# A change to a kernel

A Trainium2 kernel in raw Bass. Each change is traced through the code before it is run; then its result is given, and at the end why.

## The inputs

From the reference program:

~~~python
D_MODEL = 1024
BATCH = 1
SEQ = 256
DEPTH = 1
N_MIXERS = 3
N_LAYERS_A = len(range(0, DEPTH, N_MIXERS))
N_LAYERS_B = len(range(1, DEPTH, N_MIXERS))
N_LAYERS_C = len(range(2, DEPTH, N_MIXERS))
RMS_EPS = 1e-6
N_MOD = 6
FFN_HIDDEN = -(-8 * D_MODEL // (3 * 256)) * 256
NSA_HEAD_DIM = 64
NSA_HEADS = D_MODEL // NSA_HEAD_DIM
NSA_KV_GROUPS = 4
NSA_HEADS_PER_GROUP = NSA_HEADS // NSA_KV_GROUPS
CMP_LEN = 32
CMP_STRIDE = 16
CMP_HIDDEN = 2 * NSA_HEAD_DIM
SEL_LEN = 64
SEL_TOPK = 16
WINDOW = 512
NSA_Q_BLOCK = SEL_LEN
NSA_SCALE = NSA_HEAD_DIM ** -0.5
SEL_BIG = 1e9
NSA_IN = NSA_HEADS * NSA_HEAD_DIM + 6 * NSA_KV_GROUPS * NSA_HEAD_DIM + 3 * NSA_HEADS
RWKV_HEAD_DIM = 64
RWKV_HEADS = D_MODEL // RWKV_HEAD_DIM
DECAY_LORA = 64
AAA_LORA = 64
GATE_LORA = 128
RWKV_GN_EPS = 64e-5
POOL_WINDOWS = (2, 4, 8, 16)
POOL_GROUPS = len(POOL_WINDOWS)
POOL_GROUP_DIM = D_MODEL // POOL_GROUPS
kernel_name = "hybrid_nsa_rwkv7_pool_adaln_trunk"
~~~

The reference program's inputs, by name, type and shape:

~~~text
x: float32 [1, 256, 1024]
c: float32 [1, 1024]
ada_w: float32 [1, 1024, 6144]
ada_b: float32 [1, 6144]
norm_mix_w: float32 [1, 1024]
norm_ffn_w: float32 [1, 1024]
ffn_w_gate: float32 [1, 1024, 2816]
ffn_w_up: float32 [1, 1024, 2816]
ffn_w_down: float32 [1, 2816, 1024]
nsa_w_in: float32 [1, 1024, 2608]
nsa_cmp_pos: float32 [1, 2, 32, 64]
nsa_cmp_w1: float32 [1, 2, 2048, 128]
nsa_cmp_w2: float32 [1, 2, 128, 64]
nsa_qk_norm: float32 [1, 4, 64]
nsa_w_out: float32 [1, 1024, 1024]
rwkv_mu: float32 [0, 6, 1024]
rwkv_w_rkv: float32 [0, 3, 1024, 1024]
rwkv_w0: float32 [0, 1024]
rwkv_wd_a: float32 [0, 1024, 64]
rwkv_wd_b: float32 [0, 64, 1024]
rwkv_a0: float32 [0, 1024]
rwkv_wa_a: float32 [0, 1024, 64]
rwkv_wa_b: float32 [0, 64, 1024]
rwkv_wg_a: float32 [0, 1024, 128]
rwkv_wg_b: float32 [0, 128, 1024]
rwkv_k_k: float32 [0, 1024]
rwkv_k_a: float32 [0, 1024]
rwkv_r_k: float32 [0, 16, 64]
rwkv_ln_w: float32 [0, 1024]
rwkv_ln_b: float32 [0, 1024]
rwkv_w_out: float32 [0, 1024, 1024]
pool_w: float32 [0, 4, 256, 256]
pool_b: float32 [0, 1024]
pool_scale: float32 [0, 1024]
~~~

## The kernel

This version passes the check below. Parts that the changes do not touch are left out, as marked.

~~~python
from contextlib import ExitStack
import concourse.bass as bass
from concourse import mybir
F32 = mybir.dt.float32
F32R = mybir.dt.float32r
ALU = mybir.AluOpType
ACT = mybir.ActivationFunctionType
AX_X = mybir.AxisListType.X
P = 128
MASKED = 1e30
HUGE = 3e38
EPS = 1e-6
# ... lines 13 to 19 left out
def trunk_kernel(nc, x, c, ada_w, ada_b, norm_mix_w, norm_ffn_w, w_gate, w_up, w_down,
                 w_in, cmp_pos, cmp_w1, cmp_w2, qk_norm, w_out, out):
    _, SEQ, D = x.shape
    F = w_gate.shape[2]
    DK = qk_norm.shape[2]
    H = w_out.shape[1] // DK
    G = (w_in.shape[2] - H * DK - 3 * H) // (6 * DK)
    HG = H // G
    L = cmp_pos.shape[2]
    STRIDE = L // 2
    NC = (SEQ - L) // STRIDE + 1
    TT = SEQ // P
    KD = D // P
    NP = G // 2
    QD, KV = H * DK, G * DK
    NB = D // 512
    NJ = F // 256
    SCALE = float(DK) ** -0.5
    assert TT == 2 and KD == 8 and NP == 2 and DK == 64 and HG == 4 and L == 32 and F == NJ * 256
    HALF = 1024
    NRAW, NRING = 3, 6
    START = {"c": 0, "s": 4, "w": 8, "gates": 12, "q0": 14, "q1": 18, "out": 22}
    FFN0 = START["out"] + KD
    COLUMN = {"q0": 0, "q1": NP * HG * DK, "c": QD, "s": QD + 2 * KV, "w": QD + 4 * KV, "gates": QD + 6 * KV}
    NAT = {("s", 0): 0, ("s", 1): 1, ("w", 0): 2, ("w", 1): 3, ("q0", 0): 4, ("q0", 1): 5, ("q1", 0): 6, ("q1", 1): 7}
    ROOT = {use: n for n, use in enumerate(
        ["x", ("s", 0), ("s", 1), ("w", 0), ("w", 1), "kc", ("q0", 0), ("q0", 1), ("q1", 0), ("q1", 1),
         ("x2", 0), ("x2", 1)])}
    FIRST_BLOCK = ["G0", "U0", "G1", "U1", "D0"]
    BLOCK = ["G0", "U0", "D1", "G1", "U1", "D0"]
    def half_at(j, what):
        if isinstance(j, int) and j == 0:
            return FFN0 + FIRST_BLOCK.index(what)
        return FFN0 + 5 + 6 * (j - 1) + (0 if isinstance(j, int) and j == NJ else BLOCK.index(what))
    def slot_of(j, what):
        if isinstance(j, int):
            return half_at(j, what) % NRING
        return (FFN0 + 5 + BLOCK.index(what)) % NRING
# ... lines 58 to 83 stand in the diff
    T_AT = {use: n for n, use in enumerate(order)}
    with ExitStack() as ctx:
        def sem(name):
            return ctx.enter_context(nc.semaphore(name))
        base = (nc.sbuf_base + 31) // 32 * 32
        here = [base]
        def sized(shape):
            n = 4
            for s in shape[1:]:
                n *= s
            return (n + 31) // 32 * 32
        def at(name, shape, offset, dt=F32):
            return nc.alloc_sbuf_tensor_at(name, shape, dt, offset=offset)
        def sb(name, shape, dt=F32):
            offset = here[0]
            here[0] += sized(shape)
            return at(name, shape, offset, dt)
        def region(nbytes):
            offset = here[0]
            here[0] += nbytes
            return offset
        x_sb = sb("x_sb", [P, TT, D])
        raw = sb("raw", [P, NRAW, 2 * HALF])
        w_hi = sb("w_hi", [P, NRING, HALF], F32R)
        w_lo = sb("w_lo", [P, NRING, HALF], F32R)
        r_h = region(16384)
        h_hi = at("h_hi", [P, KD, SEQ], r_h, F32R)
        h_lo = at("h_lo", [P, KD, SEQ], r_h + 8192, F32R)
        pcT = at("pcT", [NC, 2, HG * P], r_h + 12288)
        ident = sb("ident", [P, P])
# ... lines 114 to 122 left out
        cw2 = sb("cw2", [P, 2, DK])
        qk_col = sb("qk_col", [P, 4])
        pos_col = sb("pos_col", [P, 2, STRIDE])
        norm_nat = sb("norm_nat", [8, 2, P])
        gates = sb("gates", [P, TT, 3 * H])
# ... lines 128 to 135 left out
        kcT = sb("kcT", [P, NP, 2, NC])
        kc_nat = sb("kc_nat", [G * NC, 2, DK])
        vc = sb("vc", [NC, G, DK])
        cmask = sb("cmask", [P, TT * HG, NC])
        cbias = sb("cbias", [P, NP, 2, TT * HG, NC])
        cprob = sb("cprob", [P, NP, 2 * TT * HG, NC])
        cstat = sb("cstat", [P, 4, 2 * TT * HG])
        cdist = sb("cdist", [P, TT, NC])
        kT = sb("kT", [P, NP, 2, SEQ])
# ... lines 145 to 150 left out
        qT = at("qT", [P, NP, TT, HG, P], r_qT)
# ... lines 152 to 169 left out
        blocks = at("blocks", [P, 2, STRIDE, G * NC], r_pt + 16384)
# ... lines 171 to 180 left out
        bank = [ctx.enter_context(nc.psum_tensor(f"bank{i}", [P, 512], F32)) for i in range(8)]
# ... lines 182 to 199 left out
        ada_used, rows_ready, mix_cols = sem("ada_used"), sem("rows_ready"), sem("mix_cols")
        hf_ready, hhi_ready, h_ready = sem("hf_ready"), sem("hhi_ready"), sem("h_ready")
        copied, squared, scaled = sem("copied"), sem("squared"), sem("scaled")
        gates_ready = sem("gates_ready")
        t_filled, t_drained = sem("t_filled"), sem("t_drained")
# ... lines 205 to 230 left out
        def width_of(n):
            return KD // 2 * 3 * H if START["gates"] <= n < START["q0"] else HALF
        block = ctx.enter_context(nc.Block())
        @block.sync
        def _(sp):
# ... lines 236 to 247 left out
            def small_loads(k):
# ... lines 249 to 256 left out
                if k == 1:
# ... lines 258 to 260 left out
                    sp.dma_start(cw2[:], cmp_w2[0].rearrange("v f d -> f v d")).then_inc(cw2_in, 16)
# ... lines 262 to 265 left out
            def load_in(name, part):
                u = START[name] // 2 + part
                free(u)
                if name == "gates":
# ... lines 270 to 272 left out
            def load_out(part):
# ... lines 274 to 276 left out
                v = w_out[0].rearrange("(r a i d) n -> r a d i n", r=NP, a=2, i=HG)
# ... lines 278 to 310 left out
            load_in("gates", 0)
# ... lines 312 to 318 left out
            for part in range(2):
                load_in("q1", part)
# ... lines 321 to 361 left out
        def _(gp):
# ... lines 363 to 370 left out
            g.memset(kcT[:], 0.0)
            link(g.memset(ident[:], 0.0))
            g.affine_select(out=ident[:], in_=ident[:], compare_op=ALU.not_equal, fill=1.0, base=0,
# ... lines 374 to 380 left out
            link(g.iota(cdist[:], pattern=[[P, TT], [-STRIDE, NC]], base=1 - L, channel_multiplier=1,
                        allow_small_or_imprecise_dtypes=True))
            for h in range(H):
                pr, a, i = h // (2 * HG), h // HG % 2, h % HG
                for tt in range(TT):
                    last = g.tensor_scalar(cbias[:, pr, a, tt * HG + i, :], cdist[:, tt, :], slope[h], 0.0, ALU.mult, ALU.add)
            link(last)
            link(g.memset(cmask[:], 1.0))
            g.affine_select(out=cmask[:].rearrange("p (t i) n -> p t i n", t=TT), in_=cmask[:].rearrange("p (t i) n -> p t i n", t=TT),
                            compare_op=ALU.is_ge, fill=0.0, base=1 - L, pattern=[[P, TT], [0, HG], [-STRIDE, NC]], channel_multiplier=1)
            for pr in range(NP):
                v = cbias[:, pr].rearrange("p a (t i) n -> p a t i n", t=TT)
                for a in range(2):
                    last = g.affine_select(out=v[:, a], in_=v[:, a], compare_op=ALU.is_ge, fill=MASKED, base=1 - L,
                                           pattern=[[P, TT], [0, HG], [-STRIDE, NC]], channel_multiplier=1)
            link(last)
            gp.wait_ge(ada_used, KD)
            link(g.iota(bias[:, H - 1, :], pattern=[[-1, 2 * P]], base=P, channel_multiplier=1,
                        allow_small_or_imprecise_dtypes=True))
            for h in range(H):
                last = g.tensor_scalar(bias[:, h, :], bias[:, H - 1, :], slope[h], 0.0, ALU.mult, ALU.add)
            link(last)
            for h in range(0, H, HG):
                last = g.affine_select(out=bias[:, h:h + HG, :], in_=bias[:, h:h + HG, :], compare_op=ALU.is_ge, fill=MASKED, base=P,
                                       pattern=[[0, HG], [-1, 2 * P]], channel_multiplier=1)
            last.then_inc(bias_ready, 1)
            root(("s", 0), G)
            root(("s", 1), G)
            root(("w", 0), G)
            root(("w", 1), G)
            root("kc", 1, G * NC)
            root(("q0", 0), 2 * HG)
            root(("q0", 1), 2 * HG)
            def normalise(m):
                n = P * (STEPS[m][1] + 1)
                gp.wait_ge(weight_ready, m + 1)
                for ab in range(4):
                    last = g.tensor_scalar(prob[:, m % 4, ab, 0:n], prob[:, m % 4, ab, 0:n], weight[:, m % 4, ab:ab + 1], 1.0,
# ... lines 419 to 425 stand in the diff
            root(("x2", 0), 1)
            root(("x2", 1), 1)
        @block.scalar
        def _(act):
            s = nc.scalar
            def load_bias(gr):
                for j in range(4):
                    b = 4 * gr + j
                    act.dma_start(ada_bias[32 * j:32 * j + 32, :],
                                  ada_b[0:1, 512 * b:512 * b + 512].to_broadcast([32, 512])).then_inc(bias_in[gr], 16)
            act.wait_ge(c_in, 16)
            s.activation(cols[:, C_ACT, :], cols[:, C_IN, :], ACT.Tanh, scale=0.5).then_inc(c_tanh, 1)
            n_own = [0]
            def hi(n):
                w = width_of(n)
                act.wait_ge(raw_in[unit_of(n) % NRAW], raw_target(n))
                if n >= NRING:
                    act.wait_ge(used, n - NRING + 1)
                s.activation(w_hi[:, n % NRING, 0:w], raw_half(n, w), ACT.Copy).then_inc(hi_done, 1)
            def raw_target(n):
                u = unit_of(n)
                return 16 * sum(2 if START["out"] // 2 <= v < FFN0 // 2 else 1 for v in range(u % NRAW, u + 1, NRAW))
            def hi_ffn(j, what):
                o = owner(j, what)
                slot = (FFN0 // 2 + "GUD".index(what[0])) % NRAW
                if what == "D1":
# ... lines 452 to 461 left out
            DONE = {name: START[name] + (2 if name == "gates" else 4) for name in START}
# ... lines 463 to 489 left out
            act.wait_ge(rows_ready, 1)
# ... lines 491 to 500 left out
            act.wait_ge(t_filled, T_AT["hid",] + 1)
            hid = bank[4 + T_AT["hid",] % 2][:, 0:128].rearrange("p (v n) -> p v n", v=2)[:, :, 0:G * NC]
            s.activation(gel_t[:], hid, ACT.Square).then_inc(gel_sq, 1)
# ... lines 504 to 510 left out
            act.wait_ge(used, DONE["gates"])
# ... lines 512 to 514 left out
            act.wait_ge(t_filled, T_AT["cw2",] + 1)
            kcb = bank[4 + T_AT["cw2",] % 2]
            s.activation(kc_nat[:, 0, :], kcb[0:G * NC, 0:DK], ACT.Square, accum_out=sums[0:G * NC, ROOT["kc"], 1:2]).then_inc(kc_sum, 1)
            for n in range(20, 22):
                hi(n)
            for tt in range(TT):
                square("q0", tt, tt, 512)
            act.wait_ge(rows_ready, 2)
            load_bias(2)
            def c_exp(pr):
                act.wait_ge(cs_ready, pr + 1)
                s.activation(cprob[:, pr], cprob[:, pr], ACT.Exp, scale=-1.0).then_inc(ce_ready, 1)
            def exps(m):
                n = P * (STEPS[m][1] + 1)
                for ab in range(4):
                    act.wait_ge(max_ready, 4 * m + ab + 1)
                    v = prob[:, m % 4, ab, 0:n]
                    s.activation(v, v, ACT.Exp, bias=negmax[:, m % 4, ab:ab + 1], scale=-1.0,
                                 accum_out=den[:, m % 4, ab:ab + 1]).then_inc(exp_ready, 1)
            def o_part(v):
                pr, tt = v // TT, v % TT
                act.wait_ge(pv_done, v + 1)
                s.activation(o_hi[:, tt, HG * pr:HG * pr + HG, :], bank[6][:, :].rearrange("p (i n) -> p i n", i=HG),
                             ACT.Copy).then_inc(ohi_ready, 1)
            for m in range(NS + LAG):
                if m - 1 in C_STEP:
                    c_exp(C_STEP.index(m - 1))
                if m < NS:
# ... lines 543 to 549 stand in the diff
                    o_part((m - LAG) // HG - 1)
            o_part(NP * TT - 1)
            for n in (28, 29):
                hi(n)
            for what in FIRST_BLOCK[0:2]:
                hi_ffn(0, what)
            def square_x(tt):
                for nb in range(NB):
                    act.wait_ge(x2_ready, tt * NB + nb + 1)
                    s.activation(xn[:, tt, nb * 512:nb * 512 + 512], x_sb[:, tt, nb * 512:nb * 512 + 512], ACT.Square,
                                 accum_out=sums[:, ROOT["x2", tt], 4 + nb:5 + nb]).then_inc(x2_squared, 1)
            def scale_x(tt, half):
                act.wait_ge(root_ready, ROOT["x2", tt] + 1)
                hs = slice(512 * half, 512 * half + 512)
                s.activation(xn[:, tt, hs], x_sb[:, tt, hs], ACT.Copy, scale=roots[:, ROOT["x2", tt], 0:1]).then_inc(xn2_act if half else xn2_ready, 1)
            def modulate_x(tt):
                ts = slice(tt * P, (tt + 1) * P)
                act.wait_ge(xn2T, 2 * tt + 2)
                for k in range(4, 8):
                    last = s.activation(h_f[:, k, ts], bank[4 + 2 * tt + 1][:, (k % 4) * P:(k % 4 + 1) * P], ACT.Identity,
                                        scale=cols[:, SC_FFN, k:k + 1], bias=cols[:, SH_FFN, k:k + 1])
                last.then_inc(own, 1)
            def hi_x(tt, half):
                ts = slice(tt * P, (tt + 1) * P)
                ks = slice(4 * half, 4 * half + 4)
                if half:
                    act.wait_ge(own, n_own[0] + tt + 1)
# ... lines 577 to 619 left out
        def _(ve):
# ... lines 621 to 626 left out
            def mean_eps(use, n, size, parts=P):
                v.tensor_scalar(sums[0:parts, ROOT[use], 0:n], sums[0:parts, ROOT[use], 0:n], 1.0 / size, EPS,
                                ALU.mult, ALU.add).then_inc(var_ready, 1)
            for t in range(TT):
                ve.wait_ge(x_in[t], 16)
                link(v.tensor_tensor_reduce(xn[:, t, :], x_sb[:, t, :], x_sb[:, t, :], 1.0, 0.0, ALU.mult, ALU.add,
# ... lines 633 to 635 left out
            link(v.tensor_scalar(cols[:, C_ACT, :], cols[:, C_ACT, :], 0.5, 0.5, ALU.mult, ALU.add))
            link(v.tensor_tensor(cols[:, C_ACT, :], cols[:, C_ACT, :], cols[:, C_IN, :], ALU.mult))
            v.tensor_copy(c_rep[:], spread(cols[:, C_ACT, :], 2, 32)).then_inc(c_ready, 1)
            ve.wait_ge(root_ready, ROOT["x"] + 1)
            for t in range(TT):
                v.tensor_scalar(xn[:, t, :], x_sb[:, t, :], roots[:, ROOT["x"], t:t + 1], None, ALU.mult).then_inc(xn_ready, 1)
# ... lines 642 to 644 left out
            v.tensor_scalar(qk_col[:, 0:1], pb[:, 16:17], -SCALE, None, ALU.mult)
            v.tensor_copy(qk_col[:, 1:4], pb[:, 17:20])
# ... lines 647 to 656 left out
            def rows_of(gr, bk):
                ve.wait_ge(ada_used, KD) if gr == 0 else ve.wait_ge(late_used, 16 * gr)
                ve.wait_ge(bias_in[gr], 64)
                v.tensor_tensor(rows[:, gr % 2, :], bank[bk][:, :], ada_bias[:], ALU.add).then_inc(rows_ready, 1)
# ... lines 661 to 667 left out
            v.scalar_tensor_tensor(out=as_rows(SC_MIX), in0=columns_in(pb, 2), scalar=1.0, in1=as_rows(W_MIX), op0=ALU.add, op1=ALU.mult).then_inc(cols_ready, 1)
            ve.wait_ge(cols_ready, 1)
            def modulate(i):
                for k in (2 * i, 2 * i + 1):
                    last = v.tensor_scalar(h_f[:, k, :], bank[i][:, (k % 2) * 256:(k % 2) * 256 + 256],
                                           cols[:, SC_MIX, k:k + 1], cols[:, SH_MIX, k:k + 1], ALU.mult, ALU.add)
# ... lines 674 to 688 left out
            def t_bank(*use):
                ve.wait_ge(t_filled, T_AT[use] + 1)
                return bank[4 + T_AT[use] % 2]
            def drained(*use, ins):
                ins.then_inc(t_drained, 1)
            def spread_blocks(tt, kv):
                b = t_bank("c", tt, kv)
# ... lines 696 to 705 left out
            def head_sums(name, tt, heads):
# ... lines 707 to 709 left out
                v.tensor_scalar(sums[:, ROOT[name, tt], 0:heads], sums[:, ROOT[name, tt], 0:heads], 1.0 / DK, EPS,
                                ALU.mult, ALU.add).then_inc(var_ready, 1)
            def head_scale(name, tt, dst, bk, heads):
# ... lines 713 to 716 left out
                if name[0] == "q":
                    v.tensor_tensor(dst.rearrange("p (i a d) -> p a i d", a=2, d=DK), bank[bk][:, :].rearrange("p (a i d) -> p a i d", a=2, d=DK),
                                    spread(r.rearrange("p (a i) -> p a i", a=2), 3, DK), ALU.mult).then_inc(scaled, 1)
                else:
                    v.tensor_tensor(dst.rearrange("p (h d) -> p h d", d=DK), bank[bk][:, 0:heads * DK].rearrange("p (h d) -> p h d", d=DK),
                                    spread(r, 2, DK), ALU.mult).then_inc(scaled, 1)
# ... lines 723 to 733 left out
            b = t_bank("hid")
            hid = b[:, 0:128].rearrange("p (v n) -> p v n", v=2)[:, :, 0:G * NC]
            ve.wait_ge(gel_sq, 1)
            link(v.tensor_scalar(gel_t[:], gel_t[:], GELU_A, 1.0, ALU.mult, ALU.add))
            v.tensor_tensor(gel_t[:], gel_t[:], hid, ALU.mult).then_inc(gel_in, 1)
            lo(15)
            ve.wait_ge(gel_tanh, 1)
            link(v.tensor_scalar(gel_t[:], gel_t[:], 0.5, 0.5, ALU.mult, ALU.add))
            v.tensor_tensor(gel[:], gel_t[:], hid, ALU.mult).then_inc(t_drained, 1)
# ... lines 743 to 745 left out
            for tt in range(TT):
                head_scale("w", tt, k_nat[:, tt, 1, :], 2 + tt, G)
            b = t_bank("gates")
            v.tensor_scalar(gates[:], b[:, 0:TT * 3 * H].rearrange("p (t n) -> p t n", t=TT), 0.5, 0.5, ALU.mult, ALU.add).then_inc(t_drained, 1)
            for tt in range(TT):
                b = t_bank("k", tt)
                for br in range(2):
                    last = v.tensor_scalar(kT[:, :, br, tt * P:(tt + 1) * P], b[:, br * 256:br * 256 + 256].rearrange("p (r n) -> p r n", r=NP),
                                           qk_col[:, 2 + br:3 + br], None, ALU.mult)
                last.then_inc(t_drained, 1)
                lo(17 + tt)
            lo(19)
            rows_of(1, 7)
            b = t_bank("cw2")
            ve.wait_ge(kc_sum, 1)
            v.tensor_copy(vc[:], b[0:NC, DK:DK + G * DK].rearrange("p (g d) -> p g d", g=G))
            v.tensor_scalar(sums[0:G * NC, ROOT["kc"], 0:1], sums[0:G * NC, ROOT["kc"], 1:2], 1.0 / DK, EPS,
                            ALU.mult, ALU.add).then_inc(var_ready, 1)
            ve.wait_ge(root_ready, ROOT["kc"] + 1)
            for a in range(2):
                last = v.tensor_scalar(kc_nat[:, a, :], b[0:G * NC, 0:DK], roots[0:G * NC, ROOT["kc"], 0:1], None, ALU.mult)
            last.then_inc(t_drained, 1)
            lo(20)
            def queries(pr):
                for tt in range(TT):
                    b = t_bank("q", pr, tt)
                    v.tensor_scalar(qT[:, pr, tt], b[:, :].rearrange("p (i n) -> p i n", i=HG), qk_col[:, 0:1], None, ALU.mult).then_inc(t_drained, 1)
# ... lines 773 to 784 stand in the diff
            ve.wait_ge(bias_ready, 1)
            def c_scores(pr):
                cp = cprob[:, pr]
                b = t_bank("cs", pr)
                v.tensor_tensor(cp.rearrange("p (a t) n -> p a t n", a=2), b[:, 0:2 * TT * HG * NC].rearrange("p (t a n) -> p a t n", a=2, n=NC),
                                cbias[:, pr], ALU.add).then_inc(t_drained, 1)
                ve.wait_ge(t_drained, T_AT["cs", pr] + 1)
                link(v.tensor_reduce(cstat[:, 0, :], cp, AX_X, ALU.min))
                v.tensor_tensor(cp, cp, spread(cstat[:, 0, :], 2, NC), ALU.subtract).then_inc(cs_ready, 1)
            def c_weights(pr):
                cp = cprob[:, pr]
                ve.wait_ge(ce_ready, pr + 1)
                both = cp.rearrange("p (a t) n -> p a t n", a=2)
                link(v.tensor_tensor(both, both, spread(cmask[:], 1, 2), ALU.mult))
                link(v.tensor_reduce(cstat[:, 1, :], cp, AX_X, ALU.add))
                link(v.tensor_scalar(cstat[:, 1, :], cstat[:, 1, :], 1e-30, None, ALU.max))
                link(v.reciprocal(cstat[:, 2, :], cstat[:, 1, :]))
                for a in range(2):
                    h0 = (2 * pr + a) * HG
                    last = v.tensor_tensor(cstat[:, 3, a * TT * HG:(a + 1) * TT * HG].rearrange("p (t i) -> p t i", t=TT),
                                           cstat[:, 2, a * TT * HG:(a + 1) * TT * HG].rearrange("p (t i) -> p t i", t=TT),
                                           gates[:, :, h0:h0 + HG], ALU.mult)
                link(last)
                v.tensor_tensor(cp, cp, spread(cstat[:, 3, :], 2, NC), ALU.mult).then_inc(cp_ready, 1)
            def maxima(m):
                pr, tt, i = STEPS[m]
                n = P * (tt + 1)
                ve.wait_ge(s_ready, m + 1)
                if m >= 4:
                    ve.wait_ge(t_filled, T_AT["p", m - 4, STEPS[m - 4][1]] + 1)
# ... lines 815 to 820 left out
            def weights(m):
                pr, tt, i = STEPS[m]
                ve.wait_ge(exp_ready, 4 * m + 4)
                link(v.reciprocal(recip[:, m % 4, :], den[:, m % 4, :]))
                gt = gates[:, tt, H:3 * H].rearrange("p (b r a i) -> p r i a b", b=2, r=NP, a=2)[:, pr, i]
                v.tensor_tensor(weight[:, m % 4, :].rearrange("p (a b) -> p a b", a=2), recip[:, m % 4, :].rearrange("p (a b) -> p a b", a=2),
                                gt, ALU.mult).then_inc(weight_ready, 1)
            def take_p(m):
                pr, tt, i = STEPS[m]
                if pr > 0 and i == 0:
                    ve.wait_ge(pv_done, tt + 1)
                if tt == 0:
                    b = t_bank("p", m, 0)
                    v.tensor_copy(pt[0][:, :, :, 0, i * P:(i + 1) * P], b[:, :].rearrange("p (a b n) -> p a b n", a=2, b=2)).then_inc(t_drained, 1)
                else:
                    for a in range(2):
                        b = t_bank("p", m, a)
                        v.tensor_copy(pt[1][:, a, :, :, i * P:(i + 1) * P], b[:, :].rearrange("p (b k n) -> p b k n", b=2, k=2)).then_inc(t_drained, 1)
            def take_pc(pr, tt):
                if pr * TT + tt > 0:
                    ve.wait_ge(pv_done, pr * TT + tt)
                for a in range(2):
                    b = t_bank("pc", pr, tt, a)
                    v.tensor_copy(pcT[:, a, :], b[0:NC, :]).then_inc(t_drained, 1)
            def o_rest(n):
                pr, tt = n // TT, n % TT
                ve.wait_ge(ohi_ready, n + 1)
                v.tensor_tensor(o_lo[:, tt, HG * pr:HG * pr + HG, :], bank[6][:, :].rearrange("p (i n) -> p i n", i=HG),
                                o_hi[:, tt, HG * pr:HG * pr + HG, :].bitcast(F32), ALU.subtract).then_inc(o_ready, 1)
# ... lines 850 to 855 stand in the diff
                if m < NS:
# ... lines 857 to 879 stand in the diff
                v.tensor_copy(gm_b[:, nb * 512:nb * 512 + 512], b[:, :]).then_inc(t_drained, 1)
            v.tensor_copy(as_rows(SH_FFN), columns_in(t_bank("shf"), 2)).then_inc(t_drained, 1)
            v.scalar_tensor_tensor(out=as_rows(SC_FFN), in0=columns_in(t_bank("scf"), 0), scalar=1.0, in1=as_rows(W_FFN),
                                   op0=ALU.add, op1=ALU.mult).then_inc(t_drained, 1)
            o_rest(NP * TT - 1)
            for n in (28, 29):
                lo(n)
            for what in FIRST_BLOCK[0:2]:
                lo_ffn(0, what)
            def add_y(tt):
                ve.wait_ge(y_done, 1) if tt == 0 else ve.wait_ge(used, FFN0)
                for nb in range(NB):
                    link(v.tensor_tensor(mixed[:, nb, :], bank[tt * NB + nb][:, :], gm_b[:, nb * 512:nb * 512 + 512], ALU.mult))
                    v.tensor_tensor(x_sb[:, tt, nb * 512:nb * 512 + 512], x_sb[:, tt, nb * 512:nb * 512 + 512], mixed[:, nb, :],
                                    ALU.add).then_inc(x2_ready, 1)
            def norm_x(tt):
                k = ROOT["x2", tt]
                ve.wait_ge(x2_squared, NB * (tt + 1))
                link(v.tensor_tensor(sums[:, k, 0:1], sums[:, k, 4:5], sums[:, k, 5:6], ALU.add))
                mean_eps(("x2", tt), 1, D)
                if tt == 0:
                    ve.wait_ge(root_ready, k + 1)
                    v.tensor_scalar(xn[:, tt, 0:512], x_sb[:, tt, 0:512], roots[:, k, 0:1], None, ALU.mult).then_inc(xn2_ready, 1)
            def modulate_x(tt):
                ts = slice(tt * P, (tt + 1) * P)
                ve.wait_ge(xn2T, 2 * tt + 1)
                for k in range(4):
                    last = v.tensor_scalar(h_f[:, k, ts], bank[4 + 2 * tt][:, k * P:(k + 1) * P],
                                           cols[:, SC_FFN, k:k + 1], cols[:, SH_FFN, k:k + 1], ALU.mult, ALU.add)
                last.then_inc(h2f_ready, 1)
            def rest_x(tt):
                ts = slice(tt * P, (tt + 1) * P)
                for half in (1, 0):
                    ks = slice(4 * half, 4 * half + 4)
# ... lines 914 to 925 left out
            def dve_gate(j, f):
                ve.wait_ge(th_ready, 2 * j + f + 1)
                v.scalar_tensor_tensor(out=sg[:, f, :], in0=th[:, f, :], scalar=1.0, in1=bank[4 + f][:, 0:256],
                                       op0=ALU.add, op1=ALU.mult).then_inc(dve, 1)
                ve.wait_ge(dve, n_dve[0] + 2 * j + f + 1)
                v.scalar_tensor_tensor(out=act_f[:, f, :], in0=sg[:, f, :], scalar=0.5, in1=bank[4 + f][:, 256:512],
                                       op0=ALU.mult, op1=ALU.mult).then_inc(act_ready, 1)
# ... lines 933 to 938 left out
            for nb in range(NB):
                ve.wait_ge(t_filled, T_AT["gf", nb] + 1)
                v.tensor_copy(gf_b[:, nb * 512:nb * 512 + 512], bank[6 + nb][:, :]).then_inc(t_drained, 1)
            ve.wait_ge(t_drained, T_AT["gf", NB - 1] + 1)
# ... lines 943 to 960 left out
            for tt in range(TT):
                for nb in range(NB):
                    ve.wait_ge(y2_done, tt * NB + nb + 1)
                    link(v.tensor_tensor(mixed[:, nb, :], bank[tt * NB + nb][:, :], gf_b[:, nb * 512:nb * 512 + 512], ALU.mult))
# ... lines 965 to 967 left out
        def _(pe):
# ... lines 969 to 977 left out
            for a in range(2):
                t.transpose(bank[5][:, 8 * a:8 * a + 8], norm_nat[:, a, :], ident[0:8, 0:8])
            t.transpose(bank[5][:, 16:20], qk_nat[:].rearrange("p a d -> p (a d)"), ident[0:4, 0:4])
            t.transpose(bank[5][:, 32:64], pos_nat[:].rearrange("p a d -> p (a d)"), ident[0:2 * STRIDE, 0:2 * STRIDE]).then_inc(params_t, 1)
            pe.wait_ge(c_ready, 1)
            for k in range(KD):
                if k == 4:
                    pe.wait_ge(xn_ready, TT)
                    for kk in range(KD):
                        for tt in range(TT):
                            last = t.transpose(bank[kk // 2][:, (kk % 2) * 256 + tt * P:(kk % 2) * 256 + (tt + 1) * P],
                                               xn[:, tt, kk * P:(kk + 1) * P], ident[:, :])
# ... lines 990 to 995 left out
            def turn_rows(b, gr):
                for q in range(4):
                    last = t.transpose(b[:, q * P:(q + 1) * P], rows[:, gr % 2, q * P:(q + 1) * P], ident[:, :])
                return last
            pe.wait_ge(rows_ready, 1)
# ... lines 1001 to 1009 left out
            def project(name, bks, hh):
                n = START[name] + hh
                pe.wait_ge(lo_done, n + 1)
                if name == "c":
                    pe.wait_ge(h_ready, hh + 1)
                for kk in range(2):
                    k = 2 * hh + kk
                    w = slice(kk * 512, kk * 512 + 512)
                    for tt in range(TT):
                        last = mm3(bank[bks[tt]][:, :], h_hi[:, k, tt * P:(tt + 1) * P], h_lo[:, k, tt * P:(tt + 1) * P],
                                   w_hi[:, n % NRING, w], w_lo[:, n % NRING, w], k == 0, k == KD - 1)
                last.then_inc(used, 1)
                for q in LATE_BEHIND.get(n, ()):
                    late(q)
            def t_bank(*use):
                n = T_AT[use]
                if n >= 2:
                    pe.wait_ge(t_drained, n - 1)
                return bank[4 + n % 2]
            def turn_kv(tt, kv):
                pe.wait_ge(copied, tt + 1)
                b = t_bank("c", tt, kv)
                for g in range(G):
                    last = t.transpose(b[:, g * P:(g + 1) * P], kcv[:, tt, kv * G + g].rearrange("p a d -> p (a d)"), ident[:, :])
                last.then_inc(t_filled, 1)
            def hidden(kv):
                if kv == 0:
                    t_bank("hid")
                    pe.wait_ge(cw1_in, 64)
                    pe.wait_ge(t_drained, T_AT["c", 1, 1] + 1)
                b = bank[4 + T_AT["hid",] % 2]
                for l in range(STRIDE):
                    last = t.matmul(b[:, kv * 64:kv * 64 + G * NC], cw1[:, kv, l, :], blocks[:, kv, l, :], start=(l == 0), stop=(l == STRIDE - 1))
                if kv:
                    last.then_inc(t_filled, 1)
            def turn_k(tt):
                pe.wait_ge(scaled, 3 + tt)
                b = t_bank("k", tt)
                for br in range(2):
                    for pr in range(NP):
                        last = t.transpose(b[:, (br * NP + pr) * P:(br * NP + pr + 1) * P], k_nat[:, tt, br, pr * P:(pr + 1) * P], ident[:, :])
                last.then_inc(t_filled, 1)
            for hh in range(4):
                project("c", (4, 6), hh)
            for hh in range(4):
                project("s", (0, 1), hh)
                turn_kv(hh // 2, hh % 2)
            for hh in range(4):
                project("w", (2, 3), hh)
                if hh in (1, 2):
                    hidden(hh - 1)
            pe.wait_ge(copied, 2)
            for hh in range(2):
                n = START["gates"] + hh
                pe.wait_ge(lo_done, n + 1)
                for kk in range(4):
                    k = 4 * hh + kk
                    w = slice(kk * 3 * H, (kk + 1) * 3 * H)
                    last = mm3(bank[6][0:3 * H, 0:SEQ], w_hi[:, n % NRING, w], w_lo[:, n % NRING, w], h_hi[:, k, :], h_lo[:, k, :],
                               k == 0, k == KD - 1)
                last.then_inc(used, 1)
            pe.wait_ge(copied, 4)
            pe.wait_ge(scaled, 2)
            for hh in range(4):
                project("q0", (0, 1), hh)
                if hh == 0:
                    pe.wait_ge(gates_done, 1)
                    b = t_bank("gates")
                    for tt in range(TT):
                        last = t.transpose(b[:, tt * 3 * H:(tt + 1) * 3 * H], gates_t[:, tt * P:(tt + 1) * P], ident[0:3 * H, 0:3 * H])
                    last.then_inc(t_filled, 1)
                if hh in (1, 2):
                    turn_k(hh - 1)
                if hh == 2:
                    pe.wait_ge(t_drained, T_AT["hid",] + 1)
                    pe.wait_ge(cw2_in, 16)
                    b = t_bank("cw2")
                    t.matmul(b[0:G * NC, 0:DK], gel[:, 0, :], cw2[:, 0, :], start=True, stop=True)
# ... lines 1088 to 1100 stand in the diff
                    pe.wait_ge(scaled, 5 + 2 * pr + tt)
                    for i in range(HG):
                        last = t.transpose(b[:, i * P:(i + 1) * P], q_nat[:, tt, i * P:(i + 1) * P], ident[:, :])
# ... lines 1104 to 1109 stand in the diff
                        last = t.matmul(b[:, o:o + 2 * NC], qT[:, pr, tt, i, :], kcT[:, pr, :, :].rearrange("p a n -> p (a n)"), start=True, stop=True)
                last.then_inc(t_filled, 1)
            def scores(m):
                pr, tt, i = STEPS[m]
                n = P * (tt + 1)
                if m >= 2:
                    pe.wait_ge(max_ready, 4 * (m - 1))
                for a in range(2):
                    last = t.matmul(bank[2 * (m % 2) + a][:, 0:2 * n].rearrange("p (b n) -> p b n", b=2), qT[64 * a:64 * a + 64, pr, tt, i, :],
                                    kT[64 * a:64 * a + 64, pr, :, 0:n], start=True, stop=True)
                last.then_inc(s_ready, 1)
            def turn(m):
                pr, tt, i = STEPS[m]
                pe.wait_ge(p_ready, m + 1)
                for bk in range(tt + 1):
                    b = t_bank("p", m, bk)
                    for q in range(4):
                        ab, kt = (q, 0) if tt == 0 else (2 * bk + q // 2, q % 2)
                        last = t.transpose(b[:, q * P:(q + 1) * P], prob[:, m % 4, ab, kt * P:(kt + 1) * P], ident[:, :])
                    last.then_inc(t_filled, 1)
            def turn_c(pr, tt):
                pe.wait_ge(cp_ready, pr + 1)
                for a in range(2):
                    b = t_bank("pc", pr, tt, a)
                    for i in range(HG):
                        last = t.transpose(b[0:NC, i * P:(i + 1) * P], cprob[:, pr, (a * TT + tt) * HG + i, :], ident[:, :])
                    last.then_inc(t_filled, 1)
            def values(pr, tt):
                n = pr * TT + tt
                if n == 0:
                    pe.wait_ge(scaled, 7)
                else:
                    pe.wait_ge(o_ready, n)
                pe.wait_ge(t_drained, T_AT["pc", pr, tt, 1] + 1)
# ... lines 1144 to 1152 left out
            def attention_out(ck, tiles):
                n = START["out"] + ck
                pe.wait_ge(lo_done, n + 1)
                pe.wait_ge(o_ready, TT * (ck // HG + 1))
                for tt in tiles:
                    for nb in range(NB):
                        w = slice(nb * 512, nb * 512 + 512)
                        last = mm3(bank[tt * NB + nb][:, :], o_hi[:, tt, ck, :], o_lo[:, tt, ck, :], w_hi[:, n % NRING, w], w_lo[:, n % NRING, w],
                                   ck == 0, ck == KD - 1)
                if 1 in tiles:
                    last.then_inc(used, 1)
                elif ck == KD - 1:
                    last.then_inc(y_done, 1)
            def gates_wide(name):
                for nb in range(NB):
                    gr, j = {"gm": (1, nb), "gf": (2, 2 + nb)}[name]
                    b = t_bank(name, nb) if name == "gm" else bank[6 + nb]
                    t.matmul(b[:, :], ones[32 * j:32 * j + 1, :], rows[32 * j:32 * j + 1, gr % 2, :], start=True, stop=True).then_inc(t_filled, 1)
            queries(0)
            for m in range(NS + LAG):
                if m in (0, NS // 2):
                    pe.wait_ge(t_drained, T_AT["q", 2 * m // NS, 1] + 1)
                if m == 0:
                    pe.wait_ge(scaled, 6)
                    pe.wait_ge(copied, 6)
                if m < NS:
                    scores(m)
                if m == NS:
# ... lines 1181 to 1190 stand in the diff
                    pr, tt, i = STEPS[m - LAG]
                    turn(m - LAG)
                if m in LATE_STEP:
# ... lines 1194 to 1201 stand in the diff
            values(NP - 1, TT - 1)
            turn_rows(t_bank("shf"), 1).then_inc(t_filled, 1)
            pe.wait_ge(rows_ready, 3)
            turn_rows(t_bank("scf"), 0).then_inc(t_filled, 1)
            for ck in range(LAG, HG):
                attention_out(ck, range(TT))
            def turn_x(tt):
                for half in range(2):
                    pe.wait_ge(xn2_act if half else xn2_ready, tt + 1)
                    b = bank[4 + 2 * tt + half]
                    for k in range(4):
                        last = t.transpose(b[:, k * P:(k + 1) * P], xn[:, tt, (4 * half + k) * P:(4 * half + k + 1) * P], ident[:, :])
                    last.then_inc(xn2T, 1)
            pe.wait_ge(t_drained, T_AT["scf",] + 1)
            for tt in range(TT):
                for ck in range(HG, KD):
                    attention_out(ck, [tt])
            for tt in range(TT):
                turn_x(tt)
            def gate_up(j, what):
                f = int(what[1])
                r = slot_of(j, what)
                pe.wait_ge(lo_done, half_at(j, what) + 1)
                col = 0 if what[0] == "G" else 256
                w = [tensor[:, r, :].rearrange("p (k n) -> p k n", n=P) for tensor in (w_hi, w_lo)]
                for k in range(KD):
                    last = mm3(bank[4 + f][:, col:col + SEQ], w[0][:, k, :], w[1][:, k, :], h_hi[:, k, :], h_lo[:, k, :], k == 0, k == KD - 1)
                last.then_inc(used, 1)
            def down(j, what, first=False, final=False):
# ... lines 1231 to 1234 left out
                for tt in range(TT):
                    for nb in range(NB):
                        w = slice(nb * 512, nb * 512 + 512)
# ... lines 1238 to 1276 left out
~~~

## The check

Each version is built for the chip and then run in the instruction-level simulator with its race detector on. The run must end, and the outputs must be finite and agree with the reference within bounds. A version can fail by a data race, a semaphore race, a deadlock, NaN or inf, wrong values, a read of memory that it has not written, or a refusal by the build. The simulator fills memory that was never written with NaN and refuses most reads of bytes that still belong to an earlier tile. The race detector takes semaphore waits and drains, with what follows from them, as order. Queue order serves between TensorE's matmuls and transposes, except in the row-tile case below; on another engine it does not order a compute instruction's write after an earlier compute instruction's read, whatever the distance. It also counts as data races, when nothing orders them, two engines on one PSUM bank and 32-partition quadrant, reads included; two matmuls from different row tiles of one tiling mode into one bank and quadrant; and two Pool instructions in which different Q7 cores both read or both write the same 16 partitions, the cores being counted from each operand's start partition. A wait on an engine's compute instruction covers its earlier compute instructions. Most reads of SBUF or PSUM bytes last written under another tensor's name are refused, padding included.

## Change 1, to the kernel above

~~~diff
--- before.py
+++ after.py
@@ -58,26 +58,29 @@
     STEPS = [(pr, tt, i) for pr in range(NP) for tt in range(TT) for i in range(HG)]
     NS = len(STEPS)
     LAG = 3
-    Q1_STEP = 5
-    Q1_AT = {0: 2, 1: 3}
+    Q1_STEP = 7
+    Q1_SQUARES, Q1_SUMS, Q1_ROOTS, Q1_SCALE = 3, 3, 4, 5
+    LATE_AT = 6
     C_STEP = (2, NS // 2 + 1)
-    AHEAD = {0: 22, 3: 23, 5: 24, 6: 25, 7: 26, 8: 27}
+    AHEAD = {0: 22, 1: 23, 5: 24, 6: 25, 7: 26, 8: 27}
     LATE_BEHIND = {}
     for n, q in zip(range(START["s"], START["gates"]), ((0,), (1, 2), (3,), (4, 5), (6,), (7, 8), (9,), (10,))):
         LATE_BEHIND[n] = q
     for n, q in zip(range(START["q0"], START["q1"]), ((11, 12), (13,), (14,), (15,))):
         LATE_BEHIND[n] = q
-    LATE_STEP = {Q1_STEP + 1 + n: (16 + 2 * n, 17 + 2 * n) for n in range(8)}
+    LATE_STEP = {LATE_AT + n: (16 + 2 * n, 17 + 2 * n) for n in range(8)}
     order = [("c", tt, kv) for tt in range(TT) for kv in range(2)]
-    order += [("hid",), ("gates",), ("k", 0), ("k", 1), ("cw2",), ("kc",), ("q", 0, 0), ("q", 0, 1)]
+    order += [("hid",), ("gates",), ("k", 0), ("k", 1), ("cw2",), ("q", 0, 0), ("q", 0, 1)]
     for m in range(NS + LAG):
+        if m == 0:
+            order += [("kc",)]
+        if m == Q1_STEP:
+            order += [("q", 1, 0), ("q", 1, 1)]
         if m >= LAG:
             pr, tt, i = STEPS[m - LAG]
             order += [("p", m - LAG, b) for b in range(tt + 1)]
             if i == HG - 1:
                 order += [("pc", pr, tt, a) for a in range(2)]
-        if m == Q1_STEP:
-            order += [("q", 1, 0), ("q", 1, 1)]
         if m in C_STEP:
             order += [("cs", C_STEP.index(m))]
     order += [("gm", 0), ("gm", 1), ("shf",), ("scf",), ("gf", 0), ("gf", 1)]
@@ -419,7 +422,7 @@
                                            ALU.mult, ALU.mult)
                 last.then_inc(p_ready, 1)
             for m in range(NS):
-                if m == 2:
+                if m == Q1_ROOTS:
                     root(("q1", 0), 2 * HG)
                     root(("q1", 1), 2 * HG)
                 normalise(m)
@@ -543,7 +546,7 @@
                     exps(m)
                 if m in AHEAD:
                     hi(AHEAD[m])
-                if m == 1:
+                if m == Q1_SQUARES:
                     for tt in range(TT):
                         square("q1", tt, 6 + tt, 512)
                 if m - LAG > HG and (m - LAG) % HG == 1:
@@ -773,12 +776,6 @@
             for tt in range(TT):
                 head_sums("q0", tt, 2 * HG)
             lo(21)
-            b = t_bank("kc")
-            for a in range(2):
-                hp = slice(64 * a, 64 * a + 64)
-                last = v.tensor_scalar(kcT[hp, :, a, :], b[hp, 0:G * NC].rearrange("p (r a n) -> p r a n", r=NP, a=2)[:, :, a, :],
-                                       qk_col[hp, 1:2], None, ALU.mult)
-            last.then_inc(t_drained, 1)
             for tt in range(TT):
                 head_scale("q0", tt, q_nat[:, tt, :], tt, 2 * HG)
             queries(0)
@@ -850,6 +847,15 @@
             for m in range(NS + LAG):
                 if m < NS:
                     maxima(m)
+                if m == 0:
+                    b = t_bank("kc")
+                    for a in range(2):
+                        hp = slice(64 * a, 64 * a + 64)
+                        last = v.tensor_scalar(kcT[hp, :, a, :], b[hp, 0:G * NC].rearrange("p (r a n) -> p r a n", r=NP, a=2)[:, :, a, :],
+                                               qk_col[hp, 1:2], None, ALU.mult)
+                    last.then_inc(t_drained, 1)
+                if m == Q1_STEP:
+                    queries(1)
                 if m >= LAG:
                     pr, tt, i = STEPS[m - LAG]
                     take_p(m - LAG)
@@ -857,23 +863,21 @@
                     weights(m)
                 if m >= LAG and i == HG - 1:
                     take_pc(pr, tt)
-                if m == Q1_STEP - 1:
+                if m == Q1_SCALE:
                     for tt in range(TT):
                         head_scale("q1", tt, q_nat[:, tt, :], 6 + tt, 2 * HG)
-                if m == Q1_STEP:
-                    queries(1)
                 if m - LAG > HG and (m - LAG) % HG == 1:
                     o_rest((m - LAG) // HG - 1)
                 if m in C_STEP:
                     c_scores(C_STEP.index(m))
                 if m - 1 in C_STEP:
                     c_weights(C_STEP.index(m - 1))
-                if m == 1:
+                if m == Q1_SUMS:
                     for tt in range(TT):
                         head_sums("q1", tt, 2 * HG)
                 if m - 1 in AHEAD:
                     lo(AHEAD[m - 1])
-                if m == Q1_STEP + 9:
+                if m == LATE_AT + 8:
                     rows_of(2, 7)
             for nb in range(NB):
                 b = t_bank("gm", nb)
@@ -1088,13 +1092,6 @@
                     for g in range(G):
                         last = t.matmul(b[0:NC, DK + g * DK:DK + (g + 1) * DK], gel[:, 1, g * NC:(g + 1) * NC], cw2[:, 1, :], start=True, stop=True)
                     last.then_inc(t_filled, 1)
-            pe.wait_ge(rows_ready, 2)
-            for hh in range(2):
-                project("q1", (6, 7), hh)
-                if hh == 0:
-                    pe.wait_ge(t_drained, T_AT["cw2",] + 1)
-                    b = t_bank("kc")
-                    t.transpose(b[:, 0:G * NC], kc_nat[:].rearrange("p a d -> p (a d)"), ident[0:G * NC, 0:G * NC]).then_inc(t_filled, 1)
             def queries(pr):
                 for tt in range(TT):
                     b = t_bank("q", pr, tt)
@@ -1104,6 +1101,8 @@
                     last.then_inc(t_filled, 1)
             def c_scores(pr):
                 b = t_bank("cs", pr)
+                if pr == 0:
+                    pe.wait_ge(t_drained, T_AT["kc",] + 1)
                 for tt in range(TT):
                     for i in range(HG):
                         o = (tt * HG + i) * 2 * NC
@@ -1181,10 +1180,20 @@
                     pe.wait_ge(max_ready, 4 * NS)
                 if m >= NS:
                     attention_out(m - NS, range(TT))
-                if m in Q1_AT:
-                    project("q1", (6, 7), Q1_AT[m])
+                if m == 0:
+                    pe.wait_ge(rows_ready, 2)
+                if m < 4:
+                    project("q1", (6, 7), m)
+                if m == 0:
+                    pe.wait_ge(t_drained, T_AT["cw2",] + 1)
+                    b = t_bank("kc")
+                    t.transpose(b[:, 0:G * NC], kc_nat[:].rearrange("p a d -> p (a d)"), ident[0:G * NC, 0:G * NC]).then_inc(t_filled, 1)
+                if m == Q1_STEP:
+                    queries(1)
                 if m > LAG and (m - LAG) % HG == 0:
                     values(*STEPS[m - LAG - 1][0:2])
+                if m == LATE_AT:
+                    pe.wait_ge(scaled, 8)
                 if m in LATE_STEP:
                     late(LATE_STEP[m][0])
                 if m >= LAG:
@@ -1194,8 +1203,6 @@
                     late(LATE_STEP[m][1])
                 if m >= LAG and i == HG - 1:
                     turn_c(pr, tt)
-                if m == Q1_STEP:
-                    queries(1)
                 if m in C_STEP:
                     c_scores(C_STEP.index(m))
             gates_wide("gm")
~~~

### Trace

1. Hunks in order.
 - Constants: Q1_STEP 5 to 7; Q1_SQUARES, Q1_SUMS, Q1_ROOTS, Q1_SCALE = 3, 3, 4, 5; LATE_AT = 6; AHEAD moves half 23 from m=3 to m=1; in `order`, "kc" moves behind ("q",0,*) and ("q",1,*) goes ahead of "p" at m=7.
 - Pool: q1 roots at m=4 instead of 2.
 - ACT: q1 squares (banks 6, 7) at m=3 instead of 1.
 - DVE: the kcT drain moves into m=0; queries(1) before take_p at m=7; q1 scale at m=5, sums at m=3; rows_of(2,7) at m=14.
 - PE: q1 projections at m=0..3; kc transpose in m=0; new waits `T_AT["kc",] + 1` and `scaled, 8`; queries(1) at m=7 before values and turn.

2. Turn-bank numbering. New order: c 0-3, hid 4, gates 5, k 6-7, cw2 8, q00 9, q01 10, kc 11, cs0 12 (m=2), p0 13 (m=3), p1 14, p2 15, p3 16, pc(0,0) 17-18 (m=6), q10 19, q11 20, p4 21-22 (m=7). PE issue: cw2 in the q0 projection, queries(0), kc at m=0, c_scores(0) at the end of m=2, turn from m=3, turn_c at m=6, then at m=7 queries(1) before turn(4). It matches. DVE drains: cw2, queries(0), kc after maxima(0), c_scores at m=2, take_p, take_pc, and at m=7 queries(1) before take_p(4). It matches. At m=9 both do p6 and then cs1. Counting t_filled and t_drained by index therefore remains valid.

3. kc. Is kc_nat complete, and is bank 5 free? PE runs `pe.wait_ge(t_drained, T_AT["cw2",] + 1)` = 9, which the second kc_nat write raises. t_bank for 11 waits t_drained >= 10, so q00, the previous user of bank 5, is out. Output is 60 columns, as before. DVE waits t_filled >= 12 and writes kcT, now after `ve.wait_ge(bias_ready, 1)`, so the Pool memset of kcT is behind it.

4. Who protects the kcT read? Formerly t_drained for q01 covered kc; now kc follows it. c_scores(0) adds a wait for 12 before its matmuls, while t_bank for 12 asks only 11. The added wait closes it; c_scores(1) is later on the same queue. For deadlock: DVE reaches kc after maxima(0), which needs scores(0), issued before kc on PE. No cycle.

5. q1 projection, first trip. At m=0 PE has waited scaled 6, copied 6 and t_drained 11, and has issued scores(0) into banks 0 and 1. It waits rows_ready 2, which releases bank 7 from `rows_of(1, 7)`. Bank 6 held the gate projection; `pe.wait_ge(gates_done, 1)` in q0 precedes. rows_of(1,7) needs late_used 16, supplied behind halves 4 to 11 and 14 to 17, all projected earlier. project(0) needs lo_done 19; lo(19), lo(20), lo(21) all come before the DVE loop, so the m=1..3 trips find their halves too. Last trip, m=3: n=21, used becomes 22, k ends at 7 with stop. Does anything enter banks 6 or 7 between? LATE_BEHIND stops at n=17, LATE_STEP begins at 6, values begins at m=7. The accumulation stays whole.

6. Weight ring. Half n sits in slot n % 6. hi(22) at m=0 takes slot 4 and waits used >= 17; hi(23) at m=1 takes slot 5 and waits used >= 18. Both are met by q0. hi(24) at m=5 overwrites slot 0 and waits used >= 19, given by project(0). hi(25), hi(26), hi(27) want 20, 21, 22, all given by m=3. Half 23 shares raw unit 11 with 22, so moving it earlier asks for no other load. lo(23) follows at DVE m=2.

7. Does h_hi/h_lo survive until m=3? pcT lies at r_h + 12288, within h_lo's second half. Its first write is take_pc(0,0) at DVE m=6, after t_filled of entry 17, which PE raises after project(3). A wait on an engine's compute instruction covers its earlier compute instructions, so the reads are finished. A prob overlap is only made less likely: maxima(0) already ran beside q1 projections in the passing order, without a wait between them in what is printed.

8. Statistics chain. ACT at m=3 does exps(3) and then the squares; DONE["q1"] is 22, though the body of `square` is left out. PE reaches project(3) after scores(3), needing max_ready 8, which is maxima(1). DVE sums at m=3 follow weights(3); Pool at m=4 takes the roots after normalise(3), which needs only weight_ready 4, raised before those sums. DVE scales at m=5 after root_ready. ROOT order (kc, q0, q1) is the issue order on DVE and Pool. No step waits on a later one.

9. The square scratch: could take_p(0) at DVE m=3, now before head_sums q1, touch the same bytes? The scratch's placement and the head_sums body are among the lines left out. The printed r_pt alias is `blocks`, last read by hidden(1), long before. Nothing printed shows an overlap, so this remains an unproven risk.

10. Bank 7 reuse. At PE m=6 `pe.wait_ge(scaled, 8)` precedes late(16). scaled counts s 2, w 2, q0 2, q1 2, so 8 means DVE has read bank 7, and its read came after ACT's squares through squared and the roots. DVE m=5 needs turn(2) at PE m=5 and exps(5), neither behind this wait. late covers m=6..13, two per step to 31; rows_of(2,7) at DVE m=14 waits late_used 32. Same steps as earlier.

11. Bank 6 reuse. values(0,0) at m=7 has `pe.wait_ge(scaled, 7)`, the tt=0 scale from bank 6. o_part(0) at m=8 comes after pv_done.

12. q_nat and qT. head_scale q1 rewrites q_nat at m=5; PE's queries(0) reads were covered by t_filled 11, waited for by DVE queries(0). At m=7 PE waits scaled 7 and 8 before transposing. Entry 19 needs t_drained 18 and entry 20 needs 19, both supplied by take_pc at DVE m=6, whose cp_ready comes from c_weights at m=3. DVE writes qT[:, 1], disjoint from pair 0. scores(8) waits t_drained 21 = T_AT q11 + 1. turn(4) asks t_drained 20, which is q10's drain, before take_p(4) on DVE. The sequence proceeds.

13. Row tiles and names. Scores with K=64 write banks 0 to 3 only; the kc transpose with K=60 writes bank 5, and its neighbours there are full-height or same-position. The Trainium skill puts the hazard on different row tiles in one bank and quadrant, which does not arise. In the DVE loop, `for tt in range(TT)` at m=5 and m=3 comes after take_pc's use of tt; i is not overwritten.

14. Weighing. Every moved block has its wait: kcT through t_drained 12, bank 7 through scaled 8, qT pair 1 through t_drained 21. The riskiest printed access is late(16) into bank 7, closed by `pe.wait_ge(scaled, 8)`. The unseen scratch placement of step 9 and the prob overlap of step 7 are what remains open. The forecast is a pass.

Verdict before the run: it passes the check (chance of passing: 83 in 100).

### Result

The version passed the check.

## Why change 1 passed

A near version failed with a data race:

~~~text
RaceCondition: Single-core race (core 0)
READ(kcT_78) without proper synchronization with prior op WRITE(kcT_78) which is DVE instruction #122, but this READ is only synchronized with DVE instructions through #121.
Prior Instruction I-1169 : DVE TensorScalarPtr wait:S[t_filled]>=12 out=[dt.float32@kcT_78_set:[[60, 64], [30, 2], [1, 15]]] in=[dt.float32@bank5_set:[[512, 64], [30, 2], [1, 15]], dt.float32@qk_col_66_set+1:[[4, 64], [1, 1]]] op0=AluOpType.mult reverse0=False op1=AluOpType.bypass reverse1=False apply_transpose=False is_tensor_scalar_addr=False is_scalar_tensor_tensor=False is_tensor_tensor_scan=False negate_second_output=False 
[cut]
~~~

From that version to this one:

~~~diff
--- before.py
+++ after.py
@@ -1102,4 +1102,6 @@
             def c_scores(pr):
                 b = t_bank("cs", pr)
+                if pr == 0:
+                    pe.wait_ge(t_drained, T_AT["kc",] + 1)
                 for tt in range(TT):
                     for i in range(HG):
~~~

The move of the `kc` drain is where this change could most easily break. Before it, `kc` preceded `("q", 0, 0)` and `("q", 0, 1)` in `order`, so the wait `T_AT["q", 2 * m // NS, 1] + 1` at m=0 also covered the kcT writes. Now `kc` is entry 11, behind q01 at 10, and that wait reaches only 11 drains.

`c_scores(0)` takes entry 12, and its `t_bank` waits for `n - 1`, again 11: enough to free bank 4, one short of the kcT drain that raises the count to 12. The added `pe.wait_ge(t_drained, T_AT["kc",] + 1)` waits for 12 before the matmuls read `kcT[:, pr, :, :]`.

The near version lacked just those two lines. Its message names the pair: a read of kcT ordered only through DVE #121, while #122 wrote it. The printed prior instruction is that write: it waits `S[t_filled]>=12`, which is entry 11, and its output is 64 partitions of kcT with no offset, so it is the a=0 write; the a=1 write after it carries the increment.

The deciding rule is from the check: a semaphore wait covers an engine's compute instructions up to the compute instruction that raised the awaited value, and no further. `c_scores(1)` follows on the same PE queue, so one wait serves both.

The trace in hindsight. The forecast was right. Step 4 decided it: t_bank for 12 "asks only 11", and the added wait asks 12. The entry numbers in step 2 (kc 11, cs0 12, p0 13, q10 19, q11 20) recount correctly. Step 9 left the square scratch open, and steps 7 and 8 leaned on omitted parts of `maxima` and `square`; for this schedule in the simulator the clean run settles those doubts, not for the chip.

To carry over. When a drain is moved later in a two-bank rotation, recount every wait that used to cover its output: the bank wait for entry n reaches only entry n - 2, so a reader filling the next entry needs its own wait on the moved drain, unless what it already waits for covers it, directly or through other engines.
